# A change to a kernel

A Trainium2 kernel in Tile. Each change is traced through the code before it is run; then its result is given, and at the end why.

## The inputs

From the reference program:

~~~python
D_MODEL = 1024
BATCH = 1
SEQ = 256
DEPTH = 2
GRID_W = 64
CTX_LEN = 256
N_MIXERS = 2
N_MOD = 6
NORM_EPS = 1e-6
POS_BASE = 10000.0
RNN_WIDTH = 1280
RNN_HEADS = 5
RNN_BLOCK = RNN_WIDTH // RNN_HEADS
CONV_WIDTH = 4
CONV_PAD_LEFT = 2
CONV_PAD_RIGHT = CONV_WIDTH - 1 - CONV_PAD_LEFT
LRU_C = 8.0
LAMBDA_MIN = 0.9
LAMBDA_MAX = 0.999
SGU_WIDTH = 2048
SGU_HEADS = 8
SGU_GROUP = SGU_WIDTH // SGU_HEADS
CHUNK = 128
N_EXPERTS = 64
TOP_K = 8
N_GROUPS = 8
TOPK_GROUPS = 4
EXPERTS_PER_GROUP = N_EXPERTS // N_GROUPS
EXPERT_FF = 256
SHARED_FF = 256
ROUTED_SCALE = 2.5
MOE_BLOCK = 128
kernel_name = 'hybrid_rglru_sgu_moe_dit'
_first_inputs = setup_inputs
_narrow_inputs = setup_inputs
~~~

The reference program's inputs, by name, type and shape:

~~~text
x: float32 [1, 256, 1024]
c: float32 [1, 1024]
ctx: float32 [1, 256, 1024]
c_ctx: float32 [1024]
ada_w: float32 [2, 1024, 6144]
ada_b: float32 [2, 6144]
mix_norm_g: float32 [2, 1024]
ffn_norm_g: float32 [2, 1024]
a_w_in: float32 [1, 1024, 2560]
a_conv_w: float32 [1, 4, 1280]
a_conv_b: float32 [1, 1280]
a_gate_r_w: float32 [1, 2, 5, 256, 256]
a_gate_r_b: float32 [1, 2, 1280]
a_gate_i_w: float32 [1, 2, 5, 256, 256]
a_gate_i_b: float32 [1, 2, 1280]
a_lambda: float32 [1, 2, 1280]
a_w_out: float32 [1, 1280, 1024]
b_w_in: float32 [1, 1024, 4096]
b_ln_g: float32 [1, 2048]
b_ln_b: float32 [1, 2048]
b_w_s: float32 [1, 8, 128, 128]
b_b_s: float32 [1, 8, 128]
b_w_out: float32 [1, 2048, 1024]
router_w: float32 [2, 1024, 64]
router_b: float32 [2, 64]
moe_w_gu: float32 [2, 64, 1024, 512]
moe_w_down: float32 [2, 64, 256, 1024]
shared_w_gu: float32 [2, 1024, 512]
shared_w_down: float32 [2, 256, 1024]
final_norm_g: float32 [1024]
~~~

## The kernel

This version passes the check below. Parts that the changes do not touch are left out, as marked.

~~~python
from collections import deque
from contextlib import ExitStack
import numpy as np
import concourse.bass as bass
import concourse.tile as tile
from concourse import mybir
from concourse.bass import ds
F32 = mybir.dt.float32
F32R = mybir.dt.float32r
BF = mybir.dt.bfloat16
I32 = mybir.dt.int32
AF = mybir.ActivationFunctionType
OP = mybir.AluOpType
P = 128
D = 1024
KD = 8
T = 256
# ... lines 18 to 35 left out
def make_plan():
    by = {}
    for r, u in enumerate(UNITS):
        by.setdefault(u, []).append(r)
    order = list(range(TOP))
    groups = []
    for kind in BATCHES:
        units = []
        for u in KINDS[kind]:
            r = by[u].pop(0)
            order.append(r)
# ... lines 47 to 54 left out
def spans(units):
    out = []
    i = 0
    while i < 4:
# ... lines 59 to 61 left out
        out.append((units[i][0], units[i][1], 32 * i, 32 * n))
        i += n
    return out
def runs(units):
    wide = spans(units)
    w = 128
    while any(n % w or o % w for _, _, o, n in wide):
# ... lines 69 to 72 left out
def batch_tiles():
    seen, out = set(), []
    for b in range(NG // 2):
        new = []
        for g in GROUPS[2 * b:2 * b + 2]:
            n = []
            for q, _ in g:
                if q not in seen:
                    seen.add(q)
                    n.append(q)
            new.append(n)
        top = [TOP_AT[b]] if b in TOP_AT else []
        if b == NG // 2 - 1:
            assert not top
            out.append([(p, q) for n in new for p in range(3) for q in n])
            continue
        out.append([(p, q) for n in (new[0], top, new[1]) for p in range(2) for q in n]
# ... lines 90 to 93 left out
def make_consts():
    parts = []
    def put(name, a):
        o = sum(p.shape[1] for p in parts)
        COLS[name] = (o, a.shape[1])
        parts.append(np.ascontiguousarray(a, dtype=np.float32))
    i = np.arange(P)
    put("ident", np.eye(P))
# ... lines 102 to 130 left out
def prep(i):
# ... lines 132 to 172 left out
    o["s_gu"] = g["shared_w_gu"].reshape(2, 2, 4, P, 512).transpose(0, 1, 3, 2, 4).reshape(2, 2, P, 2048)
    o["s_dn"] = g["shared_w_down"].reshape(2, 2, P, 2, 512).transpose(0, 2, 3, 1, 4).reshape(2, P, 2048)
    o = {k: np.ascontiguousarray(v) for k, v in o.items()}
# ... lines 176 to 183 stand in the diff
        self.loads, self.tiles, self.where = [], [], []
        self.slots = deque()
        self.freed, self.taken = set(), 0
        self.ready = {None}
        self.now, self.dma, self.due, self.since = 0.0, 0.0, [], {}
    def arrival(self, n):
        self.pump()
        return self.due[n] if n < len(self.due) else 1e9
    def grow(self, pool, name, n):
        self.slots.extend((pool, f"{name}{i}") for i in range(n))
        self.pump()
    def add(self, name, fn, need=None):
        self.loads.append((name, fn, need))
    def pump(self):
        while len(self.tiles) < len(self.loads) and self.slots:
            name, fn, need = self.loads[len(self.tiles)]
            if need not in self.ready:
                break
            w = self.slots.popleft()
            t = w[0].tile([P, 2048], F32, name=w[1])
            self.where.append(w)
            self.tiles.append(t)
            self.dma = max(self.dma, self.since.get(w, 0.0)) + LOAD
            self.due.append(self.dma + LATE)
            fn(t)
# ... lines 209 to 213 left out
    def tile(self, n):
        self.pump()
        assert n < len(self.tiles), (n, self.loads[n][0])
        return self.tiles[n]
    def free(self, n):
        self.freed.add(n)
        self.since[self.where[n]] = self.now
        self.slots.append(self.where[n])
# ... lines 222 to 226 left out
        rp = es.enter_context(tc.tile_pool(name="rp", bufs=1))
# ... lines 228 to 232 left out
def _body(nc, tc, a, pp, rp, ps, ps1, dr):
    V, S, G, PE = nc.vector, nc.scalar, nc.gpsimd, nc.tensor
    st = Stream(nc)
    def mm(out, lhsT, rhs, start, stop):
        PE.matmul(out, lhsT, rhs, start=start, stop=stop, skip_group_check=True)
    def mm3(out, wh, wl, xh, xl, start, stop):
        mm(out, wh, xh, start, False)
        mm(out, wh, xl, False, False)
        mm(out, wl, xh, False, stop)
    def bank(shape=(P, 512)):
        return ps.tile(list(shape), F32, name="b")
    def bcast_row(src, n, off=0):
        return bass.AP(tensor=src.tensor, offset=src.offset + off, ap=[[0, P], [1, n]])
    def w(name, ap, need=None, parts=None):
        def fn(t):
            if parts is None:
# ... lines 249 to 253 left out
        st.add(name, fn, need)
# ... lines 255 to 262 left out
    for h in range(5):
        for e in [x for p in zip("ACB", FILL[h]) for x in p]:
            if isinstance(e, str):
                plan0.append((e, h))
# ... lines 267 to 271 left out
    for kind, i in plan0[1:]:
        if kind == "A":
            w("a_in", a["a_in"][5 + i])
        elif kind == "B":
            w("gate", None, parts=[a["a_gr"][i], a["a_gi"][i]])
# ... lines 277 to 286 left out
    def moe_loads(l):
        tiles = [x for b in BATCH_TILES for x in b]
        for i, (part, q) in enumerate(tiles):
            halves = [slice(0, 1024), slice(1024, 2048)] if i >= len(tiles) - SPLIT else [slice(0, 2048)]
            def fn(t, q=q, part=part, l=l, halves=halves):
# ... lines 292 to 301 left out
            st.add(f"m{part}", fn, ("order", l))
# ... lines 303 to 337 left out
    C = {k: cst[:, o:o + n] for k, (o, n) in COLS.items()}
    ident = C["ident"]
# ... lines 340 to 348 left out
    for v in range(2):
        S.activation(out=stat[:, :, v], in_=ccs[:, v, :], func=AF.Silu)
# ... lines 351 to 364 left out
        S.activation(out=warm_t, in_=onesf[:, 0:1], func=func)
    ada_ps = {}
    def ada_mm(n, k, p):
        t = st.tile(n)
        for j in range(4):
            mm(p[32 * j:32 * j + 32, :], stat[:, k, :], t[:, 512 * j:512 * (j + 1)], k == 0, k == 7)
        st.free(n)
    def ada_done(l, c, p, tmp, name, bufs):
        r = tmp.tile([P, 512], F32, name=name, bufs=bufs)
        V.transpose(out=r, in_=p)
        r = r.rearrange("p (b r) -> p b r", b=16)
        V.tensor_tensor(out=mod[:, l, 2 * c:2 * c + 2, :], in0=r[:, :, 0].rearrange("p (v k) -> p v k", v=2),
                        in1=adab[:, l, 2 * c:2 * c + 2, :], op=OP.add)
    def ada_half(n, i, p):
        t = st.tile(n)
        for k in range(2):
            for j in range(4):
                mm(p[32 * j:32 * j + 32, :256], stat[:, 2 * i + k, :], t[:, 1024 * k + 256 * j:1024 * k + 256 * j + 256], i + k == 0, i + k == 4)
        st.free(n)
    def ada_quarter(n, i, p):
        t = st.tile(n)
        for k in range(4):
            for j in range(4):
                mm(p[32 * j:32 * j + 32, :P], stat[:, 4 * i + k, :], t[:, 512 * k + P * j:512 * k + P * j + P], i + k == 0, i + k == 4)
        st.free(n)
    def ada_quarter_done(b, p, tmp):
        r = tmp.tile([P, 512], F32, name="hf", bufs=4)[:, :P]
        V.transpose(out=r, in_=p[:, :P])
# ... lines 393 to 396 left out
    def ada_half_done(v, p, tmp, name, bufs):
        r = tmp.tile([P, 512], F32, name=name, bufs=bufs)[:, :256]
        V.transpose(out=r, in_=p[:, :256])
        V.tensor_tensor(out=mod[:, 1, v, :], in0=r.rearrange("p (b r) -> p b r", b=8)[:, :, 0], in1=adab[:, 1, v, :], op=OP.add)
    def ada_step(l, c, k, tmp):
        if k == 0:
            ada_ps[l, c] = bank() if (l, c) == (1, 1) else ps1.tile([P, 512], F32, name="s")
        ada_mm(st.reserve("ada"), k, ada_ps[l, c])
        if k == 7:
            ada_done(l, c, ada_ps[l, c], tmp, "hf", 4)
    def scale_of(out, sc, g):
        V.scalar_tensor_tensor(out=out, in0=sc, scalar=1.0, in1=g, op0=OP.add, op1=OP.mult)
    def rsqrt(m, n):
# ... lines 410 to 412 left out
        V.tensor_scalar(out=q.bitcast(I32), in0=m.bitcast(I32), scalar1=1, scalar2=None, op0=OP.logical_shift_right)
        V.tensor_scalar(out=h, in0=m, scalar1=-0.5, scalar2=None, op0=OP.mult)
        V.tensor_scalar(out=y.bitcast(I32), in0=q.bitcast(I32), scalar1=-1, scalar2=0x5F3759DF, op0=OP.mult, op1=OP.add)
        cols = [slice(i, i + 1) for i in range(n)]
        for _ in range(3):
# ... lines 418 to 424 left out
        V.reciprocal(out=q, in_=m)
        S.activation(out=y, in_=q, func=AF.Sqrt)
        V.scalar_tensor_tensor(out=m, in0=m, scalar=-0.5, in1=y, op0=OP.mult, op1=OP.mult)
        V.tensor_tensor(out=m, in0=m, in1=y, op=OP.mult)
        V.scalar_tensor_tensor(out=y, in0=m, scalar=1.5, in1=y, op0=OP.add, op1=OP.mult)
    def rstd_of(p, n, out, dg=None):
        m = pp.tile([P, n], F32, name=f"rs_m{n}")
        V.tensor_scalar(out=m, in0=p, scalar1=1.0 / D, scalar2=EPS, op0=OP.mult, op1=OP.add)
        y = pp.tile([P, n], F32, name=f"rq_y{n}")
        root(m, y, n)
        dg = rs_d if dg is None else dg
        nd = dg.shape[1]
        def spread():
            for i in range(n):
                V.tensor_scalar(out=dg[:, i % nd, :], in0=ident, scalar1=y[:, i:i + 1], scalar2=None, op0=OP.mult)
                mm(out[:, i * P:(i + 1) * P], onesf, dg[:, i % nd, :], i == 0, True)
        return y, spread
    def splitter(tmp, tiles, eng, bufs=4):
        out = []
        def get(q, last=None):
            while len(out) < min(q + 3, last or 4 * len(tiles)):
                i, c = divmod(len(out), 4)
                t = st.tile(tiles[i])[:, 512 * c:512 * c + 512]
                hi = tmp.tile([P, 512], F32R, name="wh", bufs=bufs)
                lo = tmp.tile([P, 512], F32R, name="wl", bufs=bufs)
                S.copy(out=hi, in_=t)
                eng(i, c).tensor_tensor(out=lo, in0=t, in1=hi.bitcast(F32), op=OP.subtract)
                out.append((hi, lo))
# ... lines 453 to 456 left out
    def cut(parts, c):
        return [x[:, c * P:c * P + P] for x in parts]
    class Tail:
        def __init__(self, tmp, l, gain, rw, name, bufs, per=2, some=6):
# ... lines 461 to 510 left out
    def mixer0(rx):
      with tc.tile_pool(name="m0", bufs=1) as mp, tc.tile_pool(name="m0t", bufs=2) as tp:
# ... lines 513 to 524 left out
        pe = tp.tile([P, 272], F32, name="T", bufs=2)
        cx = [tp.tile([P, 4, T], F32, name="I", bufs=2) for _ in range(2)]
# ... lines 527 to 537 left out
        for half, e in ((0, pe[:, :16].rearrange("p (k r) -> p k r", k=4).unsqueeze(3).to_broadcast([P, 4, 4, 64])),
                        (1, pe[:, 16:].rearrange("p (k c) -> p k c", k=4).unsqueeze(2).to_broadcast([P, 4, 4, 64]))):
# ... lines 540 to 544 left out
        for half in range(2):
# ... lines 546 to 556 left out
        _, spread = rstd_of(p[:, 0:4], 4, rsb, tp.tile([P, 4, P], F32, name="hf", bufs=4))
# ... lines 558 to 574 left out
        wq = splitter(tp, [2] + [base + i for i in users[1:]], split_eng)
# ... lines 576 to 594 left out
                f = tp.tile([P, 2, T], F32, name="hf", bufs=4)
# ... lines 596 to 629 left out
        held, done = deque(), []
# ... lines 631 to 656 left out
        def B(h, q):
            warm(AF.Exp)
            uc, us = ucs.pop(h)
            y = ys[h] = tp.tile([P, 2, T], F32, name="hf", bufs=4)
            for jt in range(2):
                ft = 2 * h + jt
                ta, te, ti = (tp.tile([P, 2, 512], F32, name=n, bufs=2) for n in ("T", "Tt", "I"))
                for g in range(2):
                    for d in range(2):
                        p = bank()
                        for k in range(2):
                            mm3(p, *cut(wq(q + 2 * jt + g), 2 * d + k), us[:, 0, k, :], us[:, 1, k, :], k == 0, k == 1)
                        S.activation(out=(ta, ti)[g][:, d, :], in_=p, func=AF.Tanh, scale=0.5, bias=(rb_, ib_)[g][:, d, ft:ft + 1])
                if jt:
                    wq(q + 5)
# ... lines 672 to 675 left out
                uv = uc[:, jt].rearrange("p s t -> p (s t)").unsqueeze(1).to_broadcast([P, 2, 512])
                V.scalar_tensor_tensor(out=te, in0=ta, scalar=1.0, in1=te, op0=OP.add, op1=OP.mult)
                V.tensor_scalar(out=ta, in0=te, scalar1=-1.0, scalar2=1.0, op0=OP.mult, op1=OP.add)
                V.scalar_tensor_tensor(out=te, in0=te, scalar=2.0, in1=te, op0=OP.subtract, op1=OP.mult)
                V.scalar_tensor_tensor(out=ti, in0=ti, scalar=1.0, in1=uv, op0=OP.add, op1=OP.mult)
                held.append((h, jt, y, ta, te, ti))
        def B_end(h, jt, y, ta, te, ti):
# ... lines 683 to 695 left out
            if jt:
                if h < 4:
                    done.append(h)
                else:
                    gated(h)
        def Cg(i, q):
            p = bank()
            for j in range(2):
                for k in range(8):
                    mm3(p[:, j * T:(j + 1) * T], *cut(wq(q + 2 * j + k // 4), k % 4), h0(0, k)[:, :T], h0(1, k)[:, :T], k == 0, k == 7)
            gs[i] = tp.tile([P, 2, T], F32, name="hf", bufs=4)
            S.activation(out=gs[i].rearrange("p f t -> p (f t)"), in_=p, func=AF.Gelu_apprx_tanh)
        ob = {}
        def release():
            if held:
                B_end(*held.popleft())
        def gated(h):
            yv, gv = ys.pop(h), gs.pop(h)
            hi, lo = (z[:, 2 * h:2 * h + 2, :] for z in (zh, zl))
            V.tensor_tensor(out=yv, in0=yv, in1=gv, op=OP.mult)
            (G if h < 4 else V).tensor_copy(out=hi, in_=yv)
            (G if h < 4 else V).tensor_tensor(out=lo, in0=yv, in1=hi.bitcast(F32), op=OP.subtract)
        def O(i, q):
            ob[i] = bank()
            if i == 0:
                release()
            for j in range(2):
                for f in range(8):
                    mm3(ob[i][:, j * T:(j + 1) * T], *cut(wq(q + 2 * j + f // 4), f % 4), zh[:, f, :], zl[:, f, :],
# ... lines 725 to 727 left out
        def Q(_, q):
            wq(q + 1)
            for i in range(4):
                for j in range(2):
                    for f in range(2):
                        mm3(ob[i][:, j * T:(j + 1) * T], *cut(wq(q + 2 * f + i // 2), 2 * i % 4 + j), zh[:, 8 + f, :], zl[:, 8 + f, :],
# ... lines 734 to 738 left out
        for i, (kind, j) in enumerate(plan0):
            if kind == "F":
                l, c, k = fillers[j]
                ada_step(l, c, k, tp)
                wq(4 * sum(u < i for u in users) + 1)
                continue
            if kind == "O" and j == 0:
                tail = Tail(tp, 0, mod[:, 0, 2, :], rw, "hf", 4)
# ... lines 747 to 755 left out
            n = st.reserve({"A": "a_in", "C": "a_in", "B": "gate", "O": "a_out", "Q": "a_out"}[kind])
            deque({"A": A, "B": B, "C": Cg, "O": O, "Q": Q}[kind](j, 4 * users.index(n - base)) or (), 0)
            if kind == "C":
# ... lines 759 to 761 left out
                if j == 3:
                    V.tensor_copy(out=identb, in_=ident)
# ... lines 764 to 769 left out
    def mixer1(tail):
      rsb = bank()
      _, spread = rstd_of(tail.ss, 2, rsb)
      warm(AF.Gelu_apprx_tanh)
      ada_p = bank()
      ada = [st.reserve("ada") for _ in range(4)]
      ada_half(ada[0], 0, ada_p)
      spread()
      for i in range(1, 4):
          ada_half(ada[i], i, ada_p)
      with tc.tile_pool(name="m1", bufs=1) as mp, tc.tile_pool(name="m1t", bufs=2) as tp:
        h1 = mp.tile([P, 2, 8, T], F32R, name="h1")
        s_ = mp.tile([P, 8], F32, name="s_")
        v = [mp.tile([P, 2, 512], F32, name="v", bufs=5) for _ in range(4)]
# ... lines 784 to 786 left out
        def low(k):
            V.scalar_tensor_tensor(out=h1[:, 1, k, :], in0=f[:, k, :], scalar=mod[:, 1, 0, k:k + 1],
                                   in1=h1[:, 0, k, :].bitcast(F32), op0=OP.add, op1=OP.subtract)
# ... lines 790 to 792 left out
        wq = splitter(tp, list(range(base, base + 24)), lambda i, c: G if i in (0, 8) else V)
        for k in range(8):
# ... lines 795 to 798 left out
            if 0 < k < 5:
                wq(k - 3)
        low(7)
        ada_half_done(4, ada_p, tp, "z", 4)
# ... lines 803 to 810 left out
        def proj(c, dst, after):
            pb = [bank(), bank()]
            for k in range(8):
                wts = wq(8 * c + k)
                for tt in range(2):
                    mm3(pb[tt], *(h1[:, x, k, tt * P:(tt + 1) * P] for x in range(2)), *wts, k == 0, k == 7)
            for tt in range(2):
                o = dst(c % 4, tt)
                S.activation(out=o, in_=pb[tt], func=AF.Gelu_apprx_tanh)
                after(tt, c % 4, o)
        rv = []
        def stats():
# ... lines 823 to 825 left out
            rv.append(rsqrt(vr, 2))
        rows = {}
        def ln_rows(c):
            rows[c] = [tp.tile([P, 512], F32, name="z", bufs=4) for _ in range(2)]
            for t, n in zip(rows[c], ("b_lg", "b_lb")):
                S.dma_start(t, bcast_row(a[n], 512, 512 * c))
        def ln_chunk(c):
            lg, lb = rows.pop(c)
            for tt in range(2):
                o = v[c][:, tt, :]
                V.tensor_scalar(out=o, in0=o, scalar1=mv[:, tt, 0:1], scalar2=rv[0][:, tt:tt + 1], op0=OP.subtract, op1=OP.mult)
                G.tensor_tensor(out=o, in0=o, in1=lg, op=OP.mult)
                G.tensor_tensor(out=o, in0=o, in1=lb, op=OP.add)
# ... lines 839 to 844 left out
        def proj_u(c):
            pb = [bank(), bank()]
            for k in range(8):
# ... lines 848 to 854 left out
                if (c, k) in GATE_AT:
                    b = GATE_AT.index((c, k))
                    gt.append(spatial(b))
                    if b < c:
                        gate(b)
# ... lines 860 to 862 left out
                wts = wq(8 * (4 + c) + k)
                for i in range(4):
                    mm3(pb[i // 2][:, T * (i % 2):T * (i % 2) + T], *cut(wts, i), h1[:, 0, k, :], h1[:, 1, k, :],
                        k == 0 and i % 2 == 0, k == 7)
            return pb
        def gelu(c, i, p):
            S.activation(out=u[:, 4 * c + 2 * i:4 * c + 2 * i + 2, :].rearrange("p f t -> p (f t)"), in_=p, func=AF.Gelu_apprx_tanh)
        def spatial(c):
            t = mp.tile([P, 4, T], F32, name="v", bufs=5)
            for i in range(2):
                p = bank()
                for j in range(2):
                    for tt in range(2):
                        mm(p[:, T * j + P * tt:T * j + P * tt + P], v[c][:, tt, P * (2 * i + j):P * (2 * i + j) + P], ws[:, 2 * c + i, :],
                           j == 0 and tt == 0, True)
                V.tensor_tensor(out=t[:, 2 * i:2 * i + 2, :].rearrange("p f (n q) -> p (f n) q", q=P),
                                in0=p.rearrange("p (n q) -> p n q", q=P),
                                in1=bs[:, 2 * c + i, :].unsqueeze(1).to_broadcast([P, 4, P]), op=OP.add)
            return t
        def gate(c):
            for i in range(2):
                t = gt[c][:, 2 * i:2 * i + 2, :]
                V.tensor_tensor(out=t, in0=t, in1=u[:, 4 * c + 2 * i:4 * c + 2 * i + 2, :], op=OP.mult)
        def split(c, i):
            if c not in zl:
                zl[c] = mp.tile([P, 4, T], F32R, name="v", bufs=5)
            t = gt[c][:, 2 * i:2 * i + 2, :]
            hi = zh(c)[:, 2 * i:2 * i + 2, :]
            S.copy(out=hi, in_=t)
            (G if c > 1 and i else V).tensor_tensor(out=zl[c][:, 2 * i:2 * i + 2, :], in0=t, in1=hi.bitcast(F32), op=OP.subtract)
        gt, zl, zs = [], {}, []
        def zh(c):
            if len(zs) <= min(c, 1):
                zs.append(mp.tile([P, 12 if c else 4, T], F32R, name="h1" if c else "z0"))
            return zs[0] if c == 0 else zs[1][:, 4 * c - 4:4 * c, :]
        for c in range(4):
            pu = proj_u(c)
            if c < 3:
                for i in range(2):
                    gelu(c, i, pu[i])
                if c < len(gt):
                    gate(c)
# ... lines 905 to 908 left out
        gate(3)
        wq(64)
        for c in range(2, 4):
            for i in range(2):
                split(c, i)
            wq(63 + c)
        tl = Tail(tp, 1, mod[:, 1, 2, :], rw, "z", 4)
        for dt in range(8):
            p = bank()
            for f in range(16):
                mm3(p[:, :T], *cut(wq(64 + 4 * dt + f // 4), f % 4), zh(f // 4)[:, f % 4, :], zl[f // 4][:, f % 4, :], f == 0, f == 15)
# ... lines 920 to 925 left out
    def moe(l, tail):
      rsb = bank()
      with tc.tile_pool(name=f"e{l}", bufs=1) as mp, tc.tile_pool(name=f"e{l}t", bufs=2) as tp:
        rb, s2 = later["rb"], later["s2"]
        hh = mp.tile([P, 8, T], F32R, name="hh")
        hl = mp.tile([P, 8, T], F32R, name="hl")
        def into_x(d, y):
            V.scalar_tensor_tensor(out=xT[:, d, :], in0=y, scalar=mod[:, l, 5, d:d + 1], in1=xT[:, d, :], op0=OP.mult, op1=OP.add)
        ups = deque()
# ... lines 935 to 943 stand in the diff
            while ups:
# ... lines 945 to 997 stand in the diff
        sgu = [st.reserve("s_gu") for _ in range(2)]
        if l == 0:
            ada = {k: st.reserve("ada") for k in range(LATE_FILL, 8)}
            ada_p = ada_ps[1, 1]
            for k in range(LATE_FILL, 8):
                ada_mm(ada[k], k, ada_p)
        else:
            ada = [st.reserve("ada") for _ in range(4)]
            ada_p = bank()
            for i in range(2):
                ada_half(ada[i], i, ada_p)
# ... lines 1009 to 1019 stand in the diff
        warm(AF.Silu)
        sc = mp.tile([P, 2, 64], F32, name="sc")
        for tt in range(2):
            V.scalar_tensor_tensor(out=sc[:, tt, :], in0=tail.rt[:, tt, :], scalar=rstd[:, tt:tt + 1], in1=tail.csh, op0=OP.mult, op1=OP.add)
        S.activation(out=sc, in_=sc, func=AF.Tanh, scale=0.5)
        spread()
        if l:
            for i in range(2, 4):
                ada_half(ada[i], i, ada_p)
        rsc = tp.tile([P, 512], F32, name="fl", bufs=1)[:, :T]
        S.copy(out=rsc, in_=rsb[:, :T])
        hT = tp.tile([P, 8, T], F32, name="Y", bufs=2)
        def h_part(k):
            G.tensor_tensor(out=hT[:, k, :], in0=xT[:, k, :], in1=rsc, op=OP.mult)
            S.activation(out=hT[:, k, :], in_=hT[:, k, :], func=AF.Identity, scale=s2[:, k:k + 1], bias=mod[:, l, 3, k:k + 1])
            S.copy(out=hh[:, k, :], in_=hT[:, k, :])
        def h_low(k):
            (G if k < 3 else V).tensor_tensor(out=hl[:, k, :], in0=hT[:, k, :], in1=hh[:, k, :].bitcast(F32), op=OP.subtract)
        for k in range(4):
            h_part(k)
            if k:
                h_low(k - 1)
        for k in range(4, 6):
            h_part(k)
        sel = mp.tile([P, 2, 64], F32, name="sel")
        V.scalar_tensor_tensor(out=sel, in0=sc, scalar=0.5, in1=rb[:, l, :].unsqueeze(1).to_broadcast([P, 2, 64]), op0=OP.mult, op1=OP.add)
        gm = mp.tile([P, 2, 8, 8], F32, name="gm")
        for tt in range(2):
            for g in range(8):
                V.max(out=gm[:, tt, g, :], in_=sel[:, tt, 8 * g:8 * g + 8])
        gs = mp.tile([P, 2, 8], F32, name="gs")
        V.tensor_tensor(out=gs, in0=gm[:, :, :, 0], in1=gm[:, :, :, 1], op=OP.add)
        m8 = mp.tile([P, 2, 8], F32, name="m8")
        for tt in range(2):
# ... lines 1054 to 1058 left out
        V.tensor_scalar(out=kp, in0=kp, scalar1=-2e38, scalar2=-1e30, op0=OP.is_gt, op1=OP.mult)
        selv = sel.rearrange("p t (g e) -> p (t g) e", g=8)
        V.tensor_tensor(out=selv, in0=selv, in1=kp.rearrange("p t g -> p (t g)").unsqueeze(2).to_broadcast([P, 16, 8]), op=OP.add)
        m8b = mp.tile([P, 2, 8], F32, name="m8b")
        mk = mp.tile([P, 2, 64], F32, name="mk")
        for tt in range(2):
            V.max(out=m8b[:, tt, :], in_=sel[:, tt, :])
            V.match_replace(out=mk[:, tt, :], in_to_replace=m8b[:, tt, :], in_values=sel[:, tt, :], imm_value=-3e38)
        V.tensor_scalar(out=mk, in0=mk, scalar1=-2e38, scalar2=None, op0=OP.is_le)
        mb = mp.tile([P, 2, 2, 64], BF, name="mb")
        V.tensor_copy(out=mb, in_=mk.unsqueeze(2).to_broadcast([P, 2, 2, 64]))
        if l == 0:
            ada_done(1, 1, ada_p, tp, "hf", 2)
        pc = bank()
        pos = pc[:, 0:128].rearrange("p (t e) -> p t e", t=2)
        nrow, ncol = pc[:, 128:192], pc[:, 192:193]
        for tt in range(2):
            mm(ncol, mb[:, tt].rearrange("p c e -> p (c e)"), onesb[:, 0:1], tt == 0, tt == 1)
        for tt in range(2):
            mm(nrow, onesb, mb[:, tt, 0, :], False, tt == 1)
        mm(pos[:, 0, :], ltrib, mb[:, 0, 0, :], False, True)
        mm(pos[:, 1, :], ltrib, mb[:, 1, 0, :], False, False)
        mm(pos[:, 1, :], onesb, mb[:, 0, 0, :], False, True)
        ag = tp.tile([P, 512], F32, name="fh", bufs=1)[:, :T].rearrange("p (t e) -> p t e", t=2)
        gsum = mp.tile([P, 2], F32, name="gsum")
        nc_ = mp.tile([P, 1], F32, name="nc_")
        kc = mp.tile([P, 1], F32, name="kc")
        V.tensor_scalar(out=kc, in0=ncol, scalar1=64.0, scalar2=C["kcol"], op0=OP.mult, op1=OP.add)
        kr = mp.tile([P, 64], F32, name="kr")
        V.scalar_tensor_tensor(out=kr, in0=nrow, scalar=64.0, in1=C["krow"], op0=OP.mult, op1=OP.add)
        junk = rs_d[:, 0, :]
        rank = mp.tile([P, 1], F32, name="rank")
        V.scalar_tensor_tensor(out=junk[:, :64], in0=kr, scalar=kc, in1=onesf[:, :64], op0=OP.is_gt, op1=OP.mult, accum_out=rank)
        pb = mp.tile([P, 128], F32, name="pb")
        V.scalar_tensor_tensor(out=pb, in0=C["rk"], scalar=rank, in1=C["blk"], op0=OP.is_equal, op1=OP.mult)
        po = bank()
        mm(po[0:1, 0:64], C["ecol"][0:64, :], pb[0:64, 0:64], True, True)
        order = mp.tile([1, 64], I32, name="order")
        V.tensor_scalar(out=order, in0=po[0:1, 0:64], scalar1=float(64 * l), scalar2=None, op0=OP.add)
        orders[l] = order
        st.ready.add(("order", l))
        st.now = st.dma = max(st.now, st.dma)
        st.pump()
        V.tensor_scalar(out=sc, in0=sc, scalar1=0.5, scalar2=0.5, op0=OP.mult, op1=OP.add)
        V.tensor_copy(out=nc_, in_=ncol)
        V.scalar_tensor_tensor(out=ag[:, :, 0:64], in0=pos, scalar=1.0, in1=mk, op0=OP.add, op1=OP.mult)
        for tt in range(2):
            V.scalar_tensor_tensor(out=ag[:, tt, 64:], in0=sc[:, tt, :], scalar=1.0, in1=mk[:, tt, :],
                                   op0=OP.mult, op1=OP.mult, accum_out=gsum[:, tt:tt + 1])
        V.reciprocal(out=gsum, in_=gsum)
        for tt in range(2):
            V.tensor_scalar(out=ag[:, tt, 64:], in0=ag[:, tt, 64:], scalar1=gsum[:, tt:tt + 1], scalar2=2.5, op0=OP.mult, op1=OP.mult)
        pt = bank()
        for tt in range(2):
            PE.transpose(pt[:, tt * P:(tt + 1) * P], ag[:, tt, :], ident)
        agt.append(mp.tile([P, T], F32, name="agt"))
        V.tensor_copy(out=agt[0], in_=pt[:, :T])
        for k in range(6, 8):
            h_part(k)
        for k in range(3, 8):
            h_low(k)
        up(2)
        if l:
            ada_half_done(5, ada_p, tp, "hf", 2)
        cape = mp.tile([P, 1], F32, name="cape")
        V.scalar_tensor_tensor(out=junk[:, :64], in0=pb[:, :64], scalar=1.0, in1=C["cap"], op0=OP.mult, op1=OP.mult, accum_out=cape)
        over = mp.tile([P, 1], F32, name="over")
        V.tensor_tensor(out=over, in0=nc_, in1=cape, op=OP.is_gt)
        up(0)
        p1, p2 = bank(), bank()
        mm(p1[:, :T], pb, agt[0], True, True)
        aqt = mp.tile([P, T], BF, name="aqt")
        V.tensor_copy(out=aqt, in_=p1[:, :T])
        for tt in range(2):
            mm(p2[:, tt * P:(tt + 1) * P], agt[0][:, tt * P:(tt + 1) * P], pb, tt == 0, True)
        agq = mp.tile([P, 2, 128], F32, name="agq")
        V.tensor_copy(out=agq, in_=p2[:, :T].rearrange("p (t q) -> p t q", t=2))
        up(4)
        pf = bank()
        mm(pf[0:1, 0:1], over[0:64, :], onesf[0:64, 0:1], True, True)
        flag = mp.tile([1, 1], I32, name="flag")
        V.tensor_copy(out=flag, in_=pf[0:1, 0:1])
        def overflow():
            fv = nc.values_load(flag[0:1, 0:1], min_val=0, max_val=64)
            with tc.If(fv > 0):
                pg = bank()
                mm(pg[0:64, :T], ident[:, 64:128], agt[0], True, True)
                lgt = tp.tile([P, T], F32, name="h", bufs=2)
                V.tensor_scalar(out=lgt[0:64, :], in0=agt[0][0:64, :], scalar1=cape[0:64, :], scalar2=None, op0=OP.is_gt)
                V.tensor_tensor(out=lgt[0:64, :], in0=lgt[0:64, :], in1=pg[0:64, :T], op=OP.mult)
                scr = dr.tile([64, T], F32, name=f"scr{l}")
                nc.sync.dma_start(scr, lgt[0:64, :])
                wo = tp.tile([P, 2048], F32, name="Y", bufs=2)
                with tc.For_i(0, E, 1) as r:
                    gr = tp.tile([P, T], F32, name="h", bufs=2)
                    nc.sync.dma_start(gr, scr[ds(r, 1), :].to_broadcast([P, T]))
                    fv = tp.tile([P, 512], F32, name="fl", bufs=1).rearrange("p (k t) -> p k t", k=2)
                    pq = [bank() for _ in range(2)]
                    for i in range(2):
                        nc.sync.dma_start(wo, a["m_gu"][ds(r + 64 * l, 1), i].rearrange("o p f -> (o p) f"))
                        for k in range(4):
                            for f in range(4):
                                mm(pq[f // 2][:, T * (f % 2):T * (f % 2) + T], wo[:, 512 * k + f * P:512 * k + f * P + P], hT[:, 4 * i + k, :],
                                   i + k + f % 2 == 0, i == 1 and k == 3)
                    pv = [p.rearrange("p (k t) -> p k t", k=2) for p in pq]
                    S.activation(out=fv, in_=pv[0], func=AF.Silu)
                    V.tensor_tensor(out=fv, in0=fv, in1=pv[1], op=OP.mult)
                    V.tensor_tensor(out=fv, in0=fv, in1=gr.unsqueeze(1).to_broadcast([P, 2, T]), op=OP.mult)
                    nc.sync.dma_start(wo, a["m_dn"][ds(r + 64 * l, 1)].rearrange("o p f -> (o p) f"))
                    for dt in range(8):
                        p = bank()
                        for k in range(2):
                            mm(p[:, :T], wo[:, 1024 * (dt // 4) + 512 * k + dt % 4 * P:1024 * (dt // 4) + 512 * k + dt % 4 * P + P], fv[:, k, :], k == 0, k == 1)
                        into_x(dt, p[:, :T])
        Ss, STs, xgs, gts = {}, {}, {}, {}
        def build_s(b):
            s = tp.tile([P, 2, 256], F32R, name="S", bufs=2)
            Ss[b] = s
            for i in range(2):
                for q, j, o, wd in spans(GROUPS[2 * b + i]):
                    for tt in range(2):
                        (G if b else V).tensor_scalar(out=s[:, tt, i * P + o:i * P + o + wd], in0=C["iota1"][:, j:j + wd],
                                        scalar1=agq[:, tt, q:q + 1], scalar2=None, op0=OP.is_equal)
        xt = mp.tile([P, 2, 2, D], F32R, name="xt")
        def gather(b, half):
            if half == 0:
                xgs[b] = tp.tile([P, 8, 256], F32, name="xg", bufs=1)
            xg, s = xgs[b], Ss[b]
            for d2 in range(2 * half, 2 * half + 2):
                p = bank()
                for i in range(2):
                    for n in range(4):
                        mm(p[:, 256 * i:256 * i + 256], xt[:, n // 2, n % 2, (2 * d2 + i) * P:(2 * d2 + i + 1) * P], s[:, n % 2, :], n == 0, n == 3)
                o = xg[:, 2 * d2:2 * d2 + 2, :].rearrange("p a s -> p (a s)")
                if d2 % 2:
                    S.copy(out=o, in_=p)
                else:
                    V.tensor_copy(out=o, in_=p)
        def slot_side(g):
            s = Ss[g // 2]
            p = bank()
            rr = runs(GROUPS[g])
            for q, j, o, wd in rr:
                mm(p[o:o + wd, :T], identb[:, q:q + 1].to_broadcast([P, wd]), aqt, True, True)
            sT = tp.tile([P, T], F32R, name="ST", bufs=4)
            V.tensor_scalar(out=sT, in0=p[:, :T], scalar1=C["jcol"][:, g:g + 1], scalar2=None, op0=OP.is_equal)
            STs[g] = sT
            p = bank()
            for q, j, o, wd in rr:
                for tt in range(2):
                    mm(p[o:o + wd, 0:1], s[:, tt, (g % 2) * P + o:(g % 2) * P + o + wd].bitcast(F32), agq[:, tt, 64 + q:65 + q], tt == 0, tt == 1)
            gt = tp.tile([P, 1], F32, name="gt", bufs=6)
            V.tensor_copy(out=gt, in_=p[:, 0:1])
            gts[g] = gt
        wt = {}
        last_use = {}
        for g, us in enumerate(GROUPS):
            for q, _ in us:
                last_use[q] = g
        hts, ys = {}, {}
        def take_batch(b):
            for part, q in BATCH_TILES[b]:
                wt.setdefault(q, [None] * 3)[part] = st.reserve(f"m{part}")
        gu = {}
        def gate_up(g, ks=range(8)):
            xg = xgs[g // 2]
            b0 = (g % 2) * P
            if 0 in ks:
                gu[g] = bank()
            p = gu[g]
            rr = runs(GROUPS[g])
            for k in ks:
                for q, j, o, wd in rr:
                    mm(p[o:o + wd, :], xg[:, k, b0 + o:b0 + o + wd], st.tile(wt[q][k // 4])[:, 512 * (k % 4):512 * (k % 4) + 512], k == 0, k == 7)
                if k % 4 == 3:
                    for q in sorted({u[0] for u in GROUPS[g]}):
                        if last_use[q] == g:
                            st.free(wt[q][k // 4])
# ... lines 1237 to 1239 left out
            S.activation(out=h, in_=p[:, :256], func=AF.Silu)
            V.tensor_tensor(out=h, in0=h, in1=p[:, 256:], op=OP.mult)
            hts[g] = h
        def flip(g):
            h = hts[g]
            p = bank()
            for k in range(2):
                PE.transpose(p[:, k * P:(k + 1) * P], h[:, k * P:(k + 1) * P], ident)
            o = tp.tile([P, 2, P], F32, name="ht", bufs=2)
            S.copy(out=o, in_=p[:, :256].rearrange("p (k s) -> p k s", k=2))
            hts[g] = o
        def down(g):
# ... lines 1252 to 1254 left out
            for c in range(2):
                p = bank()
                for k in range(2):
                    for q, j, o, wd in rr:
                        mm(p[o:o + wd, :], o_[:, k, o:o + wd], st.tile(wt[q][2])[:, 1024 * c + 512 * k:1024 * c + 512 * k + 512], k == 0, k == 1)
                hi = y[:, 0, 512 * c:512 * c + 512]
                S.activation(out=hi, in_=p, func=AF.Copy, scale=gts[g])
                V.scalar_tensor_tensor(out=y[:, 1, 512 * c:512 * c + 512], in0=p, scalar=gts[g], in1=hi.bitcast(F32),
                                       op0=OP.mult, op1=OP.subtract)
            ys[g] = y
            for q in sorted({u[0] for u in GROUPS[g]}):
                if last_use[q] == g:
                    st.free(wt[q][2])
        def scatter(b, tl=None):
            for d2 in range(4):
                p = bank()
                for i in range(2):
                    for n in range(4):
                        g = 2 * b + n // 2
                        mm(p[:, 256 * i:256 * i + 256], ys[g][:, n % 2, (2 * d2 + i) * P:(2 * d2 + i + 1) * P], STs[g], n == 0, n == 3)
# ... lines 1275 to 1281 left out
        def spend(what):
            st.now += COST[what]
        build_s(0)
        for tt in range(2):
            for half in range(2):
                p = bank()
                for k in range(4):
                    PE.transpose(p[:, k * P:(k + 1) * P], hT[:, 4 * half + k, tt * P:(tt + 1) * P], ident)
                hi = xt[:, 0, tt, 512 * half:512 * half + 512]
                S.copy(out=hi, in_=p)
                V.tensor_tensor(out=xt[:, 1, tt, 512 * half:512 * half + 512], in0=p, in1=hi.bitcast(F32), op=OP.subtract)
        up(4)
        gather(0, 0)
        gather(0, 1)
        spend("gather")
        spend("gather")
        overflow()
        for b in range(NB):
            if b + 1 < NB:
                build_s(b + 1)
# ... lines 1302 to 1308 stand in the diff
                for part in range(2):
                    until([wt[q][part] for q in qs])
                    gate_up(g, range(4 * part, 4 * part + 4))
                    spend("half")
                slot_side(g)
                spend("side")
                if i == 0 and b:
                    scatter(b - 1)
                    spend("scatter")
            def second(i):
                g = 2 * b + i
                flip(g)
                if b + 1 < NB:
                    gather(b + 1, i)
                    spend("gather")
                until([wt[q][2] for q in sorted({u[0] for u in GROUPS[g]})])
                down(g)
                spend("down")
            for step in (first, second) if b + 1 < NB else ():
                for i in range(2):
                    step(i)
# ... lines 1330 to 1333 left out
        up(len(ups))
        tl = Tail(tp, l, None, None, "xg", 1, 8, 2)
        warm(AF.Sqrt)
        scatter(NB - 1, tl)
# ... lines 1338 to 1343 left out
        pt = [bank() for _ in range(4)]
        def turn():
            for k in range(8):
                V.tensor_scalar(out=xo[:, k, :], in0=xT[:, k, :], scalar1=later["fing"][:, k:k + 1], scalar2=None, op0=OP.mult)
                for tt in range(2):
                    PE.transpose(pt[2 * tt + k // 4][:, k % 4 * P:k % 4 * P + P], xo[:, k, tt * P:(tt + 1) * P], ident)
# ... lines 1350 to 1378 left out
~~~

## The check

Each version is built for the chip and then run in the instruction-level simulator with its race detector on. The run must end, and the outputs must be finite and agree with the reference within bounds. A version can fail by a data race, a semaphore race, a deadlock, NaN or inf, wrong values, a read of memory that it has not written, or a refusal by the build. The simulator fills memory that was never written with NaN and refuses most reads of bytes that still belong to an earlier tile. Tile gives a tile its slot at its first write; tiles of one tag take their slots in the order in which the code first writes them, while other ready work may be reordered; a deadlock over slots is found when the kernel is built.

## Change 1, to the kernel above

~~~diff
--- before.py
+++ after.py
@@ -176,8 +176,9 @@
     o["pe"] = make_pe()
     o["cst"] = CONSTS
     return o
-LOAD, LATE = 2.94, -0.3
-COST = dict(step=1.3, down2=3.12, ready=1.44, half=3.65, side=1.0, scatter=3.5, flip=0.25, gather=2.19, down=3.72)
+LOAD, LATE = 2.6, -0.3
+COST = dict(step=1.46, down2=2.95, half=3.6, side=0.6, scatter=4.0, flip=0.25, gather=2.0, down=3.6)
+READY = 5.0
 class Stream:
     def __init__(self, nc):
         self.nc = nc
@@ -935,9 +936,11 @@
         def up(n):
             for _ in range(n):
                 if ups:
-                    fn, tile_, cost = ups.popleft()
+                    fn, tile_, cost, at = ups.popleft()
                     if tile_ is not None:
                         st.now = max(st.now, min(st.arrival(tile_), 1e8))
+                    if at:
+                        st.now = max(st.now, at[0])
                     fn()
                     st.now += cost
         def until(tiles):
@@ -945,53 +948,56 @@
                 t = max(st.arrival(n) for n in tiles)
                 if t <= st.now:
                     break
-                n = ups[0][1]
-                if t < 1e8 and n is not None and st.arrival(n) >= t:
+                _, n, _, at = ups[0]
+                if t < 1e8 and (n is not None and st.arrival(n) >= t or at and at[0] >= t):
                     break
                 up(1)
             st.now = max(st.now, max(st.arrival(n) for n in tiles))
         def lower(i, c):
             return V if c % 2 else G
-        def over_all(ns, eng=None):
+        def over_all(ns, gate=None, eng=None):
             wq = splitter(tp, ns, eng or lower, 3)
-            f, p = [], []
+            p, out, at = [], [], []
             def step(k, x):
                 if k + x == 0:
                     p.extend(ps1.tile([P, 512], F32, name="s") for _ in range(2))
+                if (k, x) == (7, 0) and gate is not None:
+                    p.append(bank())
+                    mm(p[2][:, :T], gate.to_broadcast([P, P]), agt[0], True, True)
                 wts = wq(k)
                 for j in range(2):
                     mm3(p[x][:, T * j:T * j + T], *cut(wts, 2 * x + j), hh[:, k, :], hl[:, k, :], k == 0 and j == 0, k == 7)
                 if k + x == 8:
-                    f.append(tp.tile([P, 512], F32, name="hf", bufs=2))
-                    S.activation(out=f[0], in_=p[0], func=AF.Silu)
-                    V.tensor_tensor(out=f[0], in0=f[0], in1=p[1], op=OP.mult)
-            ups.append((lambda: wq(-1), ns[0], 0.0))
-            ups.extend([(lambda k=k, x=x: step(k, x), ns[min(k + 2, 7) // 4], COST["step"] / 2) for k in range(8) for x in range(2)])
-            return f
-        def all_down(f, n, gate):
+                    finish()
+                    at.append(st.now + COST["step"] / 2 + READY)
+            def finish():
+                f = tp.tile([P, 512], F32, name="hf", bufs=2)
+                fv = f.rearrange("p (k t) -> p k t", k=2)
+                hi = tp.tile([P, 2, T], F32R, name="fh", bufs=1)
+                lo = tp.tile([P, 2, T], F32R, name="fl", bufs=1)
+                S.activation(out=f, in_=p[0], func=AF.Silu)
+                if gate is not None:
+                    V.tensor_tensor(out=fv, in0=fv, in1=p[2][:, :T].unsqueeze(1).to_broadcast([P, 2, T]), op=OP.mult)
+                V.tensor_tensor(out=f, in0=f, in1=p[1], op=OP.mult)
+                S.copy(out=hi, in_=fv)
+                V.tensor_tensor(out=lo, in0=fv, in1=hi.bitcast(F32), op=OP.subtract)
+                out.extend((hi, lo))
+            ups.append((lambda: wq(-1), ns[0], 0.0, None))
+            ups.extend([(lambda k=k, x=x: step(k, x), ns[min(k + 2, 7) // 4], COST["step"] / 2, None) for k in range(8) for x in range(2)])
+            return out, at
+        def all_down(f, n):
+            f, at = f
             wq = splitter(tp, [n], lower, 3)
-            hi, lo = [], []
-            def ready():
-                hi.append(tp.tile([P, 2, T], F32R, name="fh", bufs=1))
-                lo.append(tp.tile([P, 2, T], F32R, name="fl", bufs=1))
-                fv = f[0].rearrange("p (k t) -> p k t", k=2)
-                if gate is not None:
-                    p = bank()
-                    mm(p[:, :T], gate.to_broadcast([P, P]), agt[0], True, True)
-                    V.tensor_tensor(out=fv, in0=fv, in1=p[:, :T].unsqueeze(1).to_broadcast([P, 2, T]), op=OP.mult)
-                S.copy(out=hi[0], in_=fv)
-                V.tensor_tensor(out=lo[0], in0=fv, in1=hi[0].bitcast(F32), op=OP.subtract)
-                wq(-1)
             def step(c):
                 pb2 = [bank(), bank()]
                 for k in range(2):
                     wts = wq(2 * c + k)
                     for d in range(4):
-                        mm3(pb2[d // 2][:, T * (d % 2):T * (d % 2) + T], *cut(wts, d), hi[0][:, k, :], lo[0][:, k, :], k == 0 and d % 2 == 0, k == 1)
+                        mm3(pb2[d // 2][:, T * (d % 2):T * (d % 2) + T], *cut(wts, d), f[0][:, k, :], f[1][:, k, :], k == 0 and d % 2 == 0, k == 1)
                 for d in range(4):
                     into_x(4 * c + d, pb2[d // 2][:, T * (d % 2):T * (d % 2) + T])
-            ups.append((ready, n, COST["ready"]))
-            ups.extend([(lambda c=c: step(c), n, COST["down2"]) for c in range(2)])
+            ups.append((lambda: wq(-1), n, 0.0, None))
+            ups.extend([(lambda c=c: step(c), n, COST["down2"], at) for c in range(2)])
         agt = []
         st.dma = st.now
         st.due = [min(x, st.now) for x in st.due]
@@ -1009,11 +1015,11 @@
         ngu = [[st.reserve("n_gu") for _ in range(2)] for _ in range(NAT)]
         sdn = st.reserve("s_dn")
         ndn = [st.reserve("n_dn") for _ in range(NAT)]
-        prev = (over_all(sgu, lambda i, c: G if i == 0 and c < 2 else lower(i, c)), sdn, None)
+        prev = (over_all(sgu, eng=lambda i, c: G if i == 0 and c < 2 else lower(i, c)), sdn)
         for e in range(NAT):
-            f = over_all(ngu[e])
+            f = over_all(ngu[e], ident[:, 64 + e:65 + e])
             all_down(*prev)
-            prev = (f, ndn[e], ident[:, 64 + e:65 + e])
+            prev = (f, ndn[e])
         all_down(*prev)
         up(1)
         rstd, spread = rstd_of(tail.ss, 2, rsb)
@@ -1302,7 +1308,7 @@
             take_batch(b)
             if b in TOP_AT:
                 q = TOP_AT[b]
-                all_down(over_all(wt[q][:2]), wt[q][2], pb[:, 64 + q:65 + q])
+                all_down(over_all(wt[q][:2], pb[:, 64 + q:65 + q]), wt[q][2])
             def first(i):
                 g = 2 * b + i
                 qs = sorted({u[0] for u in GROUPS[g]})
~~~

### Trace

1. The diff, in order.
 - Constants: `LOAD`, `COST` altered, key `ready` dropped, `READY = 5.0` added. They feed only the Python-side time estimate.
 - `up`, `until`: queue entries grow from 3 to 4 fields, the last being a list `at`.
 - `over_all`: new `gate` parameter. A bank is taken at step (7,0) for the gate matmul. `finish` writes `f` (tag "hf", bufs 2), `hi` ("fh", bufs 1) and `lo` ("fl", bufs 1).
 - `all_down`: `ready` removed, `wq(-1)` is its own entry, and the steps read `f[0]`, `f[1]`.
 - Callers: `eng=` keyword, gate passed to `over_all`, and `prev` has two fields.

2. Queue fields. Every printed append has four: `(lambda: wq(-1), ns[0], 0.0, None)`, the sixteen steps with `None`, `(lambda: wq(-1), n, 0.0, None)`, and the two down steps with `at`. `up` unpacks four and `until` unpacks four. `at` is `[]` until the (7,1) step of the same unit, and that step precedes its down steps in the FIFO, so `at[0]` exists when it is used. `COST["ready"]` has no remaining printed user.

3. Arguments. `over_all(sgu, eng=...)` leaves gate `None`. `over_all(ngu[e], ident[:, 64 + e:65 + e])` and `over_all(wt[q][:2], pb[:, 64 + q:65 + q])` fill gate by position. `over_all` returns `(out, at)`, and `all_down(*prev)` receives `((out, at), n)` and unpacks it. In `all_down(over_all(...), wt[q][2])` the argument is evaluated first, so the over entries are queued before the down entries.

4. Gate bank. Over k in 0..7 and x in 0..1, `k + x == 0` only at (0,0), so `p` gets its two "s" tiles there. (7,0) appends `p[2]`. `k + x == 8` occurs only at (7,1), where `finish` runs. Does `p[x]` ever hit `p[2]`? No, since x is 0 or 1. The matmul writes columns 0..255 of one bank with start True, within the one-bank limit.
 The operands are fp32 `gate.to_broadcast([P, P])` and `agt[0]`. Is `agt[0]` present? The first gated unit begins after the 17 shared entries. The printed calls up to the first gather are `up(1)`, `up(2)`, `up(0)`, `up(4)`, `up(4)`, 11 entries, and `agt.append` comes before most of them. Python order therefore has it filled.

5. Arithmetic. Before: silu(p0)·p1, then gate. Now: silu(p0), gate, p1. The gate is a per-token factor, and `fv` views columns as (k, t), matching `T * j` in `p[x]`. Only rounding differs. Each `tensor_tensor` has one PSUM input (`p[2]` or `p[1]`) and one SBUF input. The Trainium skill's PSUM page allows one PSUM tensor input to a VectorE instruction, so both are legal. Writes of `hi` and `lo` go to SBUF, all 512 columns, before the down matmuls read them.

6. Slots of "fh" and "fl". The queue is over(s), over(n0), down(s), over(n1), down(n0), and so on. `finish(n0)` now writes `hi`(n0) before down(s), which reads `hi`(s), and the tag has one slot. Question: does `hi`(n0) wait on something that waits on it?
 `hi`(n0) needs the release of `hi`(s), hence the matmuls of down(s). Those need four wh/wl splits of `sdn`, banks, and `hi`(s)/`lo`(s), already written.
 - wh/wl, bufs 3: earlier holders are the eight splits of over(n0), read by its step matmuls, none of which touches `hi`(n0).
 - Banks: `p[2]`(n0) is read by the VectorE gate multiply into `f`(n0), not by `hi`. Banks taken in between for gather, gate_up, slot_side and scatter do not read `hi`(n0).
 - The S.copy for wh(`sdn`) stands after the S.copy of `hi`(n0) in the code on the same engine. It needs neither its result nor its slot. The scheduler orders by readiness, and only first writes within one tag keep code order, so the wh copy can go ahead of the blocked copy.
 The chain is: wh copy, down(s) matmuls, release of `hi`(s), `hi`(n0). There is no edge back, so it is a stall rather than a cycle, provided ready work passes an instruction that is waiting for a slot.

7. "hf", bufs 2. `f`(s) is read by `hi`(s) and `lo`(s). `f`(n0) takes the other slot and stays until `hi`(n0). `f`(n1) takes the slot of `f`(s), already readable out. The next unit's `f` needs `f`(n0) gone, hence down(s), which is earlier in the queue. The last pair is over(last), down(last-1), down(last), which has the same shape as step 6. A top unit's over follows all of these, so its "fh" write comes after the down that reads the preceding tile.

8. "s" banks. p(n1) needs p0 and p1 of n0 read. They are read by Silu and the product into `f`(n0), neither of which needs "fh" or "fl". That closes the one other path back to step 6.

9. Other users of "fh"/"fl": `rsc` ("fl"), `ag` ("fh") and the overflow branch's `fv` ("fl"). All precede `finish(s)`, since only 11 of the 17 entries run before `overflow()`. Their readers (`h_part`, the transposes, the branch's own matmuls) are issued before it too, so no reader lies behind a later writer.

10. Splitter. `wq(-1)` makes min(2, 4) = 2 splits. Step c=0 calls `wq(0)`, reaching 3, and `wq(1)`, reaching 4. Step c=1 adds none. The fourth split needs the first one's slot, freed by the k=0 matmuls issued before `wq(1)`. No other unit's wh tile comes between, as only the FIFO uses them in this phase.

11. Time estimate. Changed costs move when `until` runs entries. If a needed load is not yet issued, arrival is 1e9, and `t < 1e8` stops the new break, so entries keep being spent and slots freed. If the head entry's tile is not issued while the main one is, arrival 1e9 >= t breaks. Loads issue in order, and no assert is shown to fire. Lines 1330 to 1333 are left out.

12. Weighing. Names, values, operands and first reads hold. The riskiest new access is the write of `hi`(n0) into the single "fh" slot ahead of down(s)'s reads in code order. It is closed by the absence of any dependency from down(s) on `hi`(n0), with reordering past the blocked copy. If the builder could not pass that copy, a slot deadlock would be the failure. The forecast is a pass with that reservation.

Verdict before the run: it passes the check (chance of passing: 68 in 100).

### Result

The version deadlocked.

~~~text
DeadlockException: Deadlock detected!
Tile fh_3288 (needed by I-3293, InstTensorCopy from kernel.py::982) is waiting for a slot of tag 'fh' (without tag= or offset=, a tile's tag is its name) of pool 'e0t' (bufs=1); all of that tag's slots are held by fh_3048.
Tile wr7_3325 (needed by I-3326, InstDMACopy from kernel.py::302) is waiting for a slot of tag 'wr7' (without tag= or offset=, a tile's tag is its name) of pool 'rp' (bufs=1); all of that tag's slots are held by wr7_2457.
If the tiles on a line above must be live at the same time, raise bufs= for their tag or give some of them another tag.
  line 1381, in kernel: with tile.TileContext(nc) as tc:
~~~

## Trying a fix

The S.copy into `hi` in `finish` (line 982, I-3293) waits for the one "fh" slot of e0t, held by fh_3048. Counting the queued work, the pair is likely `hi` of n0 behind `hi` of the shared unit. The queue runs over(s), over(n0), down(s), so the move of the split into `finish` writes hi(n0) before the code of down(s), whose matmuls release hi(s). Their `wh` copies follow the blocked copy on the same engine, and the run shows no way past it. The wr7 line, a DMA behind wr7_2457, is likely its consequence. "fl" has the same shape. A repair can put each split after the preceding down. Splitting at the head of `all_down` does so for both tags; `bufs=2` would cost 4 KiB per partition of unknown room.

~~~diff
--- before.py
+++ after.py
@@ -974,13 +974,9 @@
                 f = tp.tile([P, 512], F32, name="hf", bufs=2)
                 fv = f.rearrange("p (k t) -> p k t", k=2)
-                hi = tp.tile([P, 2, T], F32R, name="fh", bufs=1)
-                lo = tp.tile([P, 2, T], F32R, name="fl", bufs=1)
                 S.activation(out=f, in_=p[0], func=AF.Silu)
                 if gate is not None:
                     V.tensor_tensor(out=fv, in0=fv, in1=p[2][:, :T].unsqueeze(1).to_broadcast([P, 2, T]), op=OP.mult)
                 V.tensor_tensor(out=f, in0=f, in1=p[1], op=OP.mult)
-                S.copy(out=hi, in_=fv)
-                V.tensor_tensor(out=lo, in0=fv, in1=hi.bitcast(F32), op=OP.subtract)
-                out.extend((hi, lo))
+                out.append(fv)
             ups.append((lambda: wq(-1), ns[0], 0.0, None))
             ups.extend([(lambda k=k, x=x: step(k, x), ns[min(k + 2, 7) // 4], COST["step"] / 2, None) for k in range(8) for x in range(2)])
@@ -989,4 +985,12 @@
             f, at = f
             wq = splitter(tp, [n], lower, 3)
+            def ready():
+                fv = f.pop()
+                hi = tp.tile([P, 2, T], F32R, name="fh", bufs=1)
+                lo = tp.tile([P, 2, T], F32R, name="fl", bufs=1)
+                S.copy(out=hi, in_=fv)
+                V.tensor_tensor(out=lo, in0=fv, in1=hi.bitcast(F32), op=OP.subtract)
+                f.extend((hi, lo))
+                wq(-1)
             def step(c):
                 pb2 = [bank(), bank()]
@@ -997,5 +1001,5 @@
                 for d in range(4):
                     into_x(4 * c + d, pb2[d // 2][:, T * (d % 2):T * (d % 2) + T])
-            ups.append((lambda: wq(-1), n, 0.0, None))
+            ups.append((ready, n, 0.0, None))
             ups.extend([(lambda c=c: step(c), n, COST["down2"], at) for c in range(2)])
         agt = []
~~~

Every "fh" and "fl" write now follows, in code order, all reads of its predecessor. `f` lives until its own down begins, at most two "hf" tiles at once, which `bufs=2` covers; no space is added. Gate placement, costs and `at` stay, so loads are issued and freed in the same Python order. What remains is the gate bank held from step (7,0), plus any fault at wr7 that the first one hid; both look unlikely. Chance of passing: 85 in 100.

The patched version passed the check.

The pass bears out the slot order as the fault; which edge held the `wh` copies back is not shown. The patch was not run on a chip. It cures the fault and gives up splitting n0 before down(s); gate move and costs stay. `READY` still counts from `finish`, though the split is now a later entry of cost 0.0. The split need not follow the preceding down if both tags have two slots. An alternative is therefore two slots for "fh" and "fl", at each use, with "hf" cut to one, if room is made for the 2 KiB more per partition that it takes.

## Why change 1 failed

The message shows the wait: a first write cannot go on while all slots of its tag are held. A holder's slot comes back only after its last access, here the matmuls of down(shared). Before the change, `ready` wrote the pair after the preceding down, so one slot per tag sufficed. The numbers from fh_3288 to I-3293 leave room for the gate multiply, so the blocked copy belongs to a gated unit, and n0 is the first. Counting on from it, the `lo` subtraction, the four splits of down(shared) with four numbers each, two bank tiles and twelve matmuls end at 3324. The load wr7_3325 comes next, so wr7_2457 is most likely `sdn`, whose splits had not all run. The lines of the splitter that free it are left out.

On a chip. The build stops while the instructions are being ordered, so no program exists and nothing reaches a chip.

The trace in hindsight. Step 6 found the inversion and the right pair, then closed it wrongly: "the wh copy can go ahead of the blocked copy". That took "other ready work may be reordered" as a guarantee that ScalarE work passes an instruction waiting for a slot. Nothing printed gave that guarantee, and step 12 named the reservation yet still forecast a pass.

Step 7 leans on the same closure by giving the last pair "the same shape as step 6", and step 8 tests data dependencies, not engine order. The patched version needs no such passing: each split follows the preceding down in the code. The counts of steps 4 and 10 hold: 11 entries before the first gather, two splits and then four in down.

To carry over. When an allocation moves ahead of the previous generation's readers under a one-slot tag and the engine's order is fixed, as under `tc.manual_schedule`, check whether producing those readers' operands needs later work on the engine of the blocked write, and do not count on that work passing it.
